# A change to a kernel

A Trainium2 kernel in Tile. Each change is traced through the code before it is run; then its result is given, and at the end why.

## The inputs

From the reference program:

~~~python
D_MODEL = 1024
BATCH = 1
SEQ = 1024
DEPTH = 2
N_META = 16
ATT_HEAD_DIM = 64
ATT_HEADS = D_MODEL // ATT_HEAD_DIM
ATT_KV_HEADS = ATT_HEADS // 8
ATT_WIDTH = ATT_HEADS * ATT_HEAD_DIM
ATT_KV_WIDTH = ATT_KV_HEADS * ATT_HEAD_DIM
WINDOW = 128
ATT_BLOCK = 128
ROT_DIM = ATT_HEAD_DIM // 4
ROPE_THETA = 500000.0
M_HEADS = 4
M_V_DIM = D_MODEL // M_HEADS
M_QK_DIM = M_V_DIM // 2
M_WIDTH = M_HEADS * M_V_DIM
M_QK_WIDTH = M_HEADS * M_QK_DIM
CHUNK = 64
CONV_K = 4
MIX_WIDTH = ATT_WIDTH + M_WIDTH
SPLIT_SIZES = (ATT_WIDTH, ATT_KV_WIDTH, ATT_KV_WIDTH, ATT_WIDTH,
               M_QK_WIDTH, M_QK_WIDTH, M_WIDTH, M_HEADS, M_HEADS, M_WIDTH, M_WIDTH)
IN_WIDTH = sum(SPLIT_SIZES)
EPS = 1e-6
NEG = -1e30
kernel_name = "hymba_swa_sink_mlstm_hybrid"
_drawn_inputs = setup_inputs
def setup_inputs(seed: int = 0) -> dict:
    key = jax.random.key(seed)
    ks = jax.random.split(key, 13)
    f32 = jnp.float32
    n = lambda k, shape, s: jax.random.normal(k, shape, f32) * s
    return {
        "x": n(ks[0], (BATCH, SEQ, D_MODEL), 1.0),
        "meta": n(ks[1], (N_META, D_MODEL), 1.0),
        "norm_g": 1.0 + n(ks[2], (DEPTH, D_MODEL), 0.02),
        "w_in": n(ks[3], (DEPTH, D_MODEL, IN_WIDTH), D_MODEL ** -0.5),
        "attn_q_norm_g": 1.0 + n(ks[4], (DEPTH, ATT_HEAD_DIM), 0.02),
        "attn_k_norm_g": 1.0 + n(ks[5], (DEPTH, ATT_HEAD_DIM), 0.02),
        "attn_sink": n(ks[6], (DEPTH, ATT_HEADS), 0.5),
        "mlstm_conv_w": n(ks[7], (DEPTH, CONV_K, 2 * M_QK_WIDTH), CONV_K ** -0.5),
        "mlstm_conv_b": n(ks[8], (DEPTH, 2 * M_QK_WIDTH), 0.02),
        "mlstm_b_i": n(ks[9], (DEPTH, M_HEADS), 0.1),
        "mlstm_b_f": jnp.linspace(3.0, 6.0, M_HEADS, dtype=f32)[None, :] + n(ks[10], (DEPTH, M_HEADS), 0.1),
        "mlstm_out_norm_g": 1.0 + n(ks[11], (DEPTH, M_WIDTH), 0.02),
        "w_out": n(ks[12], (DEPTH, MIX_WIDTH, D_MODEL), 0.5 * MIX_WIDTH ** -0.5),
    }
def setup_inputs(seed=0):
    import zlib
    import numpy as np
    out = dict(_drawn_inputs(seed))
    spreads = {}
    factors = {'norm_g': 8.0,
     'attn_q_norm_g': 8.0,
     'attn_k_norm_g': 8.0,
     'attn_sink': 8.0,
     'mlstm_conv_b': 48.505,
     'mlstm_b_i': 64.0,
     'mlstm_out_norm_g': 8.0}
    for name, (base, spread) in spreads.items():
        noise = np.random.default_rng([zlib.crc32(name.encode()), seed]).standard_normal(out[name].shape)
        drawn = base * np.exp(spread * noise) if base else spread * noise
        out[name] = __import__('jax').numpy.asarray(drawn.astype(out[name].dtype))
    for name, factor in factors.items():
        out[name] = (out[name] * factor).astype(out[name].dtype)
    return out
~~~

## The kernel

This version passes the check below. Parts that the changes do not touch are left out, as marked.

~~~python
import math
from contextlib import ExitStack
import numpy as np
import concourse.bacc as bacc
import concourse.bass as bass
import concourse.tile as tile
from concourse import mybir
from concourse.bass_utils import run_bass_kernel_spmd
F32 = mybir.dt.float32
F32R = mybir.dt.float32r
U32 = mybir.dt.uint32
AF = mybir.ActivationFunctionType
ALU = mybir.AluOpType
N_META, SEQ, D = 16, 1024, 1024
L = N_META + SEQ
DEPTH = 2
HEADS, KV, DH = 16, 2, 64
MH, MQK, MV = 4, 128, 256
EPS = 1e-6
NEG = -1e30
THETA = 500000.0
IN_WIDTH = 6408
C_AQ, C_AK, C_AG, C_MQ, C_MK, C_MV, C_MI, C_MO, C_MG = (
    0, 1024, 1280, 2304, 2816, 3328, 4352, 4360, 5384)
TT = [(0, 16)] + [(16 + 128 * i, 128) for i in range(8)]
CH = [(0, 272, range(0, 3)), (272, 384, range(3, 6)), (656, 384, range(6, 9))]
NR = 36
UW = 1152
NPAIR = 8
# ... lines 30 to 51 left out
def build(ctx, tc, I, O):
    nc = tc.nc
    ve, sc, gp, pe, sy = nc.vector, nc.scalar, nc.gpsimd, nc.tensor, nc.sync
    in_order = [False]
    def pin(ins):
        return tc.keep_in_program_order(ins) if in_order[0] else ins
    PS = bass.MemoryType.PSUM
    cp = ctx.enter_context(tc.tile_pool(name="const", bufs=1))
    big = ctx.enter_context(tc.tile_pool(name="big", bufs=1))
    sm = ctx.enter_context(tc.tile_pool(name="small", bufs=1))
    up = ctx.enter_context(tc.tile_pool(name="units", bufs=16))
    tp_ = ctx.enter_context(tc.tile_pool(name="t384", bufs=5))
    ptp = ctx.enter_context(tc.tile_pool(name="p512", bufs=4))
    wkp = ctx.enter_context(tc.tile_pool(name="work", bufs=5))
    rawp = ctx.enter_context(tc.tile_pool(name="raw", bufs=2))
    dr = ctx.enter_context(tc.tile_pool(name="scratch", bufs=1, space=bass.MemoryType.DRAM))
    pj = ctx.enter_context(tc.tile_pool(name="pj", bufs=2, space=PS))
# ... lines 69 to 71 left out
    def banks(*pools):
        stage[0].close()
        stage[0] = ExitStack()
        for name, n in pools:
            bp[name] = stage[0].enter_context(
                tc.tile_pool(name=name, bufs=n, space=PS, reuse_waits="tile"))
    def bank(tag):
        return bp[tag].tile([128, 512], F32, name=tag)
    WORK = (("pt", 2), ("pss", 2), ("po", 2))
    banks(*WORK)
    H = big.tile([128, 16, L], F32R, name="H")
    HM = big.tile([128, 8, 48], F32R, name="HM")
    RING = big.tile([128, NPAIR, 2, 2, 264], F32R, name="RING")
    ring_i = [0]
    x1 = dr.tile([L, D], F32, name="x1")
    em = dr.tile([2, NR, 128], F32, name="em")
    spool = dr.tile([16, 128, L], F32, name="spool")
    class Rot:
        def __init__(self, views):
            self.v, self.i = views, 0
        def __call__(self):
            v = self.v[self.i % len(self.v)]
            self.i += 1
            return v
    def unit(dt=F32):
        return up.tile([128, UW], dt, name="u")
    def t384(n=384):
        return tp_.tile([128, 384], F32, name="t")[:, :n]
    def p512(dt, n=512):
        return ptp.tile([128, 516], dt, name="p512")[:, :n]
    def w1k(dt=F32):
        return wkp.tile([128, 272], dt, name="w1k")
    cst = cp.tile([128, 166], F32, name="cst")
    sy.dma_start(cst, I["cst"])
    ident = cst[:, 0:128]
    nhalf = cst[:, 128:164]
    hrow = cst[:, 164:166]
    mask = cp.tile([128, 256], F32, name="mask")
    neg = cp.tile([128, 1], F32, name="neg")
    ve.memset(neg, NEG)
    kcs = cp.tile([128, 2, 9, 8], F32, name="kcs")
    tri = cp.tile([128, 128], F32, name="tri")
    ptm = [cp.tile([128, 128], F32R, name=f"ptm{i}") for i in range(2)]
    ptm_i = [0]
    def wpair(segs, kt, raw=None):
        eng = gp if raw is None else ve
        if raw is None:
            raw = rawp.tile([128, 2, 264], F32, name="raw")
# ... lines 120 to 122 left out
        for src, c0, n in segs:
# ... lines 124 to 126 left out
        hi, lo = pair[:, 0, :, 0:o], pair[:, 1, :, 0:o]
        sc.activation(hi, raw[:, :, 0:o], AF.Copy)
        eng.tensor_tensor(lo, raw[:, :, 0:o], hi, op=ALU.subtract)
        return pair
    def wgroup(l, segs, raws=(None,) * 4):
        w = I["w_in"][l]
        ps = [wpair([(w, c, n) for c, n in segs], 2 * i, raws[i]) for i in range(4)]
        return [(ps[k // 2][:, 0, k % 2], ps[k // 2][:, 1, k % 2]) for k in range(8)]
    def wout(l, k, c0, i):
        raw = rawp.tile([128, 2, 264], F32, name="raw").rearrange("p a b -> p (a b)")[:, 0:512]
        pair = RING[:, ring_i[0] % NPAIR]
        ring_i[0] += 1
        sy.dma_start(raw, I["w_out"][l][k * 128:(k + 1) * 128, c0:c0 + 512])
        hi, lo = [pair[:, a].rearrange("p a b -> p (a b)")[:, 0:512] for a in range(2)]
        sc.activation(hi, raw, AF.Copy)
        (ve if i % 3 == 2 else gp).tensor_tensor(lo, raw, hi, op=ALU.subtract)
        return hi, lo
    def mm3(out, pairs):
        n = len(pairs) * 3
        i = 0
        for (ah, al), (bh, bl) in pairs:
            for a, b in ((ah, bh), (ah, bl), (al, bh)):
                pin(pe.matmul(out, a, b, start=(i == 0), stop=(i == n - 1)))
                i += 1
    def fold(ps, n):
        a = w1k()
        sc.activation(a[:16, :n], ps[32:48, :n], AF.Copy)
        ve.tensor_tensor(a[:16, :n], ps[:16, :n], a[:16, :n], op=ALU.add)
        return a
    def projT(wg, co, t0, n):
        ps = bank("pj")
        mm3(ps[:, :n], [((wh[:, co:co + 128], wl[:, co:co + 128]),
                         (H[:, k, t0:t0 + n], H[:, 8 + k, t0:t0 + n]))
                        for k, (wh, wl) in enumerate(wg)])
        return ps
    def projN(wg, t, ncol):
        t0, p = TT[t]
        ps = bank("pj")
# ... lines 165 to 174 left out
    def mm3_parts(out, pairs, parts):
        n = len(pairs)
        def part(a, e):
            for k in range(a, e):
                (ah, al), (bh, bl) = pairs[k]()
                for i, (x, y) in enumerate(((ah, bh), (ah, bl), (al, bh))):
                    pin(pe.matmul(out(), x, y, start=(k + i == 0), stop=(k == n - 1 and i == 2)))
        return [lambda a=n * i // parts, e=n * (i + 1) // parts: part(a, e) for i in range(parts)]
    def chain(tasks, f):
        last = tasks[-1]
        return tasks[:-1] + [lambda: (last(), f())]
    def projT_parts(wgf, co, t0, n, done):
        box = []
        def out():
            if not box:
                box.append(bank("pj"))
            return box[0][:, :n]
        def pair(k):
            wh, wl = wgf()[k]
            return (wh[:, co:co + 128], wl[:, co:co + 128]), (H[:, k, t0:t0 + n], H[:, 8 + k, t0:t0 + n])
        return chain(mm3_parts(out, [lambda k=k: pair(k) for k in range(8)], 4 if n > 300 else 3),
                     lambda: done(box[0]))
    def projN_parts(wgf, ts, ncol, done):
        if ts[0] == 0:
            return [lambda: done(projN(wgf(), 0, ncol))]
        box = []
        out = []
        def dst(i, p):
            if not box:
                box.append(bank("pj"))
            return box[0][:p, ncol * i:ncol * i + ncol]
        def pair(k, t0, p):
            wh, wl = wgf()[k]
            return (H[:, k, t0:t0 + p], H[:, 8 + k, t0:t0 + p]), (wh[:, 0:ncol], wl[:, 0:ncol])
        for i, t in enumerate(ts):
            t0, p = TT[t]
            out += mm3_parts(lambda i=i, p=p: dst(i, p), [lambda k=k, t0=t0, p=p: pair(k, t0, p) for k in range(8)], 3)
        return chain(out, lambda: done(box[0]))
    def weave(fg, bg):
        done = 0
        for i, f in enumerate(fg):
            f()
            upto = (i + 1) * len(bg) // len(fg)
            for g in bg[done:upto]:
                g()
            done = upto
    def norm_tile(t, xh, ssq_ap, gbc):
        t0, p = TT[t]
        v = sm.tile([128, 2], F32, name="nv", bufs=2)
# ... lines 224 to 243 left out
    def load_g(l):
        out = []
        for i in range(4):
            g = w1k()
            sy.dma_start(g[:, 0:256], I["norm_g"][l, 256 * i:256 * i + 256].partition_broadcast(128))
            out.append(g)
        return out
    def load_tile(t):
        t0, p = TT[t]
        xt = unit()
        sy.dma_start(xt[:p, 0:D], I["meta"] if t == 0 else I["x"][t0 - 16:t0 + 112, :])
        return xt
    def first_norm(t, xt, G):
        t0, p = TT[t]
        st = sm.tile([128, 2], F32, name="nst", bufs=2)
        xg = []
        for i in range(2):
            j = bank("pss") if i else bank("po")
            sc.activation(j[:p, :], xt[:p, 512 * i:512 * i + 512], AF.Square, accum_out=st[:p, i:i + 1])
            y = p512(F32)
            gp.tensor_tensor(y[:p, :], xt[:p, 512 * i:512 * i + 512], G[:p, 512 * i:512 * i + 512], op=ALU.mult)
            xg.append(y)
        norm_tile(t, xg, st[:p, 0:2], None)
    snk = cp.tile([128, 2, HEADS], F32, name="snk")
    qrt = cp.tile([128, 4, 9, 8], F32, name="qrt")
    gb = cp.tile([128, 2, 8], F32, name="gb")
    cw = cp.tile([128, 2, 48], F32, name="cw")
    def load_rows():
        rows = w1k()[0:96, 0:128]
        for l in range(DEPTH):
            r0 = 48 * l
            sy.dma_start(rows[r0:r0 + 32, :], I["mlstm_conv_w"][l].rearrange("k (j p) -> (k j) p", p=128))
            sy.dma_start(rows[r0 + 32:r0 + 40, :], I["mlstm_conv_b"][l].rearrange("(j p) -> j p", p=128))
            sy.dma_start(rows[r0 + 40:r0 + 48, :], I["mlstm_out_norm_g"][l].rearrange("(j p) -> j p", p=128))
        return rows
    def parameters():
        sy.dma_start(tri, I["tri"])
        for l in range(DEPTH):
            sy.dma_start(snk[:, l, :], I["attn_sink"][l].partition_broadcast(128))
            sy.dma_start(gb[:, l, 0:4], I["mlstm_b_i"][l].partition_broadcast(128))
            sy.dma_start(gb[:, l, 4:8], I["mlstm_b_f"][l].partition_broadcast(128))
    def parameters2(rows):
        p0 = bank("po")
        pin(pe.transpose(p0[:, 0:96], rows, ident[0:96, 0:96]))
        p0v = p0[:, 0:96].rearrange("p (l c) -> p l c", l=2)
        ve.tensor_scalar(cw[:, :, 0:40], p0v[:, :, 0:40], 0.5, None, ALU.mult)
        ve.tensor_copy(cw[:, :, 40:48], p0v[:, :, 40:48])
        for t in ptm:
            ve.tensor_scalar(t, ident, 0.0, None, ALU.mult)
    for l in range(DEPTH):
        last = l == DEPTH - 1
        first_q = 1 if last else 0
        Ks = [unit(F32R) for _ in range(2)]
        AV = unit(F32R)[:, 0:896].rearrange("p (t c) -> p t c", t=7)
        DV = unit(F32R)[:, 0:896].rearrange("p (t c) -> p t c", t=7)
        VM = sm.tile([128, 2, 2, 128], F32R, name="VM")
        KR = unit()[:, :].rearrange("p (t c) -> p t c", t=9)
        VR = unit()[:, :].rearrange("p (t c) -> p t c", t=9)
        SS = []
        blk = [0, 0]
        def k_chain(kg, ta, tb):
            nt = tb - ta
            X = unit()
            ssk = sm.tile([128, 2, 10], F32, name="ssk", bufs=2)
            KQ = X[:, 0:nt * 128]
            kr = KR[:, ta:tb, :]
            flat = kr.rearrange("p t c -> p (t c)")
            sc.activation(KQ, flat, AF.Square)
            sq, rk = ssk[:, 0, 0:2 * nt], ssk[:, 1, 0:2 * nt]
            ve.tensor_reduce(sq, KQ.rearrange("p (a c) -> p a c", c=64), axis=mybir.AxisListType.X, op=ALU.add)
            ve.tensor_scalar(sq, sq, 1.0 / DH, EPS, ALU.mult, ALU.add)
            gp.tensor_tensor(rk, sq, nhalf[:, 0:2 * nt], op=ALU.pow)
            k4 = kr.rearrange("p t (v c) -> p t v c", v=2)
            shp = [128, nt, 2, 64]
            ve.tensor_tensor(k4, k4, rk.rearrange("p (t v c) -> p t v c", t=nt, c=1).to_broadcast(shp), op=ALU.mult)
            ve.tensor_tensor(k4, k4, kg[:, 0:64].rearrange("p (a b c) -> p a b c", a=1, b=1).to_broadcast(shp),
                             op=ALU.mult)
            rope(ve, k4, X[:, 640:1152], [kcs[:, 0, ta:tb], kcs[:, 1, ta:tb]] * 2, nt, 2)
            k5 = k4[:, :, :, 16:64]
            ve.tensor_tensor(k5, k5, kg[:, 80:128].rearrange("p (a b c) -> p a b c", a=1, b=1)
                             .to_broadcast([128, nt, 2, 48]), op=ALU.mult)
        def rope(eng, x4, tmp, cs, nt, nh):
            n = nt * nh * 8
            p = x4.shape[0]
            tm = [tmp[:p, n * i:n * i + n].rearrange("p (t v c) -> p t v c", t=nt, v=nh) for i in range(2)]
            cb = [c.rearrange("p t (v c) -> p t v c", v=1).to_broadcast([p, nt, nh, 8]) for c in cs]
            x1, x2 = x4[:, :, :, 0:8], x4[:, :, :, 8:16]
            eng.tensor_tensor(tm[0], x2, cb[1], op=ALU.mult)
            eng.tensor_tensor(tm[1], x1, cb[3], op=ALU.mult)
            eng.tensor_tensor(x1, x1, cb[0], op=ALU.mult)
            eng.tensor_tensor(x2, x2, cb[2], op=ALU.mult)
            eng.tensor_tensor(x1, x1, tm[0], op=ALU.subtract)
            eng.tensor_tensor(x2, x2, tm[1], op=ALU.add)
        def k_stacks(kv, g):
            s0 = 64 * kv
            def put(src, c0, n):
                for d in (s0, 64 - s0):
                    hi, lo = [T[d:d + 64, 576 * g:576 * g + 576].rearrange("p (a c) -> p a c", a=4)[:, :, c0:c0 + n]
                              for T in Ks]
                    if d == s0:
                        own = hi
                    sc.activation(hi, src, AF.Copy)
                    ve.tensor_tensor(lo, src, own, op=ALU.subtract)
            ps = bank("pj")
            pin(pe.transpose(ps[:, 0:16], KR[:16, 0, :], ident[:16, :16]))
            put(ps[s0:s0 + 64, 0:16].rearrange("p (a c) -> p a c", a=1).to_broadcast([64, 4, 16]), 0, 16)
            ps = bank("pj")
            for i in range(4):
                pin(pe.transpose(ps[:, 128 * i:128 * i + 128], KR[:, 4 * g + 1 + i, :], ident))
            put(ps[s0:s0 + 64, 0:512].rearrange("p (a c) -> p a c", a=4), 16, 128)
        def v_stacks(kv, g):
            w = slice(64 * kv, 64 * kv + 64)
            def put(T, src, eng):
                sc.activation(T[:, :, 0:64], src, AF.Copy)
                eng.tensor_tensor(T[:, :, 64:128], src, T[:, :, 0:64], op=ALU.subtract)
            a, e = (1, 5) if g == 0 else (5, 8)
            put(AV[:, a - 1:e - 1], VR[:, a:e, w], gp)
            a, e = (2, 5) if g == 0 else (5, 9)
            d = w1k()[:, 0:64 * (e - a)].rearrange("p (t c) -> p t c", c=64)
            gp.tensor_tensor(d, VR[:, a:e, w], VR[:, a - 1:e - 1, w], op=ALU.subtract)
            put(DV[:, a - 2:e - 2], d, gp)
        def v_meta():
            x = w1k()[0:64, 0:128]
            for i in range(4):
                sy.dma_start(x[16 * i:16 * i + 16], VR[:16, 0])
            vs = x.rearrange("p (v c) -> p v c", v=2)
            for h in range(2):
                hi, lo = [VM[0:64, :, h, c:c + 64] for c in (0, 64)]
                sc.activation(hi, vs, AF.Copy, scale=hrow[0:64, h:h + 1])
                ve.scalar_tensor_tensor(lo, vs, hrow[0:64, h:h + 1], hi, ALU.mult, ALU.subtract)
        def kv_tasks():
            if l == 0:
                xt = {0: load_tile(0)}
                G = unit()
                sy.dma_start(G[:, 0:D], I["norm_g"][0].partition_broadcast(128))
                xt[1], xt[2] = load_tile(1), load_tile(2)
            if l == 0:
                ws = [unit() for _ in range(2)]
                wg = wgroup(l, [(C_AK, 256)],
                            [ws[i // 2][:, 528 * (i % 2):528 * (i % 2) + 528].rearrange("p (a b) -> p a b", a=2)
# ... lines 384 to 398 left out
            for i, (c, o) in enumerate(((0, 64), (1, 72), (0, 72), (1, 64))):
                gp.tensor_tensor(qrt[:, i], kcs[:, c], kg[:, o:o + 8].rearrange("p (a c) -> p a c", a=1)
                                 .to_broadcast([128, 9, 8]), op=ALU.mult)
            ve.memset(KR[:, 0, :], 0.0)
            for i in range(4):
                ve.tensor_scalar(VM[:, i // 2, i % 2, :], ident, 0.0, None, ALU.mult)
            for t, (t0, p) in enumerate(TT):
                if l == 0 and t + 2 < 9:
                    first_norm(t + 2, xt[t + 2], G)
                ps = projN(wg, t, 256)
                ve.tensor_copy(KR[:p, t, :], ps[:p, 0:128])
                sc.activation(VR[:p, t, :], ps[:p, 128:256], AF.Copy, scale=0.5)
                if t == 0:
                    v_meta()
                if t == 5:
                    k_chain(kg, 0, 5)
            k_chain(kg, 5, 9)
            if l == 0:
                parameters2(rows)
        def q_tasks(m, wgf, st):
            def batch(x4, nt, a, p, r, T):
                ve.tensor_tensor(x4, x4, r.rearrange("p t (v c) -> p t v c", c=1).to_broadcast([p, nt, 4, 64]),
                                 op=ALU.mult)
                rope(ve, x4, T, [qrt[:p, i, a:a + nt] for i in range(4)], nt, 4)
            def finish(ts, ps):
                t, n = ts[-1], 256 * len(ts)
                p = TT[t][1]
                if ts[0] in (first_q, 1, 5):
                    st["X", t > 4] = unit()
                    if "ss" not in st or t > 4:
                        st["T"] = t384()
                        st["ss"] = sm.tile([128, 2, 5, 4], F32, name="ssq_", bufs=2)
                    if t == 0:
                        ve.memset(st["ss"][:, 0, 4], 1.0)
                        st["XM"] = w1k()[:16, 0:256]
                ss = st["ss"]
                i = (ts[0] - 1) % 4 if t else 4
                x = st["XM"] if t == 0 else st["X", t > 4][:, 256 * i:256 * i + n]
                sq = t384(256)[:p] if t == 0 else ps[:p, 0:n]
                sc.activation(x, ps[:p, 0:n], AF.Copy)
                sc.activation(sq, ps[:p, 0:n], AF.Square)
                ve.tensor_reduce(ss[:p, 0, i:i + len(ts)], sq.rearrange("p (a c) -> p a c", c=64),
                                 axis=mybir.AxisListType.X, op=ALU.add)
                if t not in (4, 8):
                    return
                n = 5 if t == 4 and first_q == 0 else 4
                ve.tensor_scalar(ss[:, 0, 0:n], ss[:, 0, 0:n], 64.0 * EPS, None, ALU.add)
                gp.tensor_tensor(ss[:, 1, 0:n], ss[:, 0, 0:n],
                                 nhalf[:, 0:4 * n].rearrange("p (t v) -> p t v", v=4), op=ALU.pow)
                x4 = st["X", t > 4][:, 0:1024].rearrange("p (t v c) -> p t v c", t=4, v=4)
                batch(x4, 4, t - 3, 128, ss[:, 1, 0:4], st["T"])
                if n == 5:
                    batch(st["XM"].rearrange("p (t v c) -> p t v c", t=1, v=4), 1, 0, 16, ss[:16, 1, 4:5], st["T"])
            tl = ([[0]] if first_q == 0 else []) + [[1, 2], [3, 4], [5, 6], [7, 8]]
            return [x for ts in tl for x in projN_parts(wgf, ts, 256, lambda ps, ts=ts: finish(ts, ps))]
        def q_stacks(j, g):
            st, qs = A[j], A[j]["q"]
            c0 = 128 * (j % 2)
            U = unit(F32R)
            st["Q", g] = U
            def put(Q, ps, n):
                Q = Q.rearrange("p (h c) -> p h c", h=2)
                sc.activation(Q[0:64, 0], ps[0:64, 0:n], AF.Copy)
                sc.activation(Q[64:128, 1], ps[64:128, 0:n], AF.Copy)
                ve.tensor_tensor(Q[64:128, 0], ps[0:64, 0:n], Q[0:64, 0], op=ALU.subtract)
                ve.tensor_tensor(Q[0:64, 1], ps[64:128, 0:n], Q[64:128, 1], op=ALU.subtract)
            if g == 0 and first_q == 0:
                pm_ = bank("pj")
                pin(pe.transpose(pm_[:, 0:16], qs["XM"][:, c0:c0 + 128], ident[:16, :16]))
                put(U[:, 1024:1056], pm_, 16)
            ps = bank("pj")
            X = qs["X", g == 1]
            for i in range(4):
                pin(pe.transpose(ps[:, 128 * i:128 * i + 128], X[:, 256 * i + c0:256 * i + c0 + 128], ident))
            put(U[:, 0:1024], ps, 512)
        def g_tasks(j, wgf, co, st):
            def chunk_parts(c):
                a, n, _ = CH[c]
                e = a + n
                a = N_META if (c == 0 and last) else a
                def finish(ps):
                    if c == 0:
                        st["G"] = unit()
                    th = t384(e - a)
                    sc.activation(th, ps[:, :e - a], AF.Tanh, scale=0.5)
                    ve.scalar_tensor_tensor(st["G"][:, a:e], th, 1.0, ps[:, :e - a], ALU.add, ALU.mult)
                return projT_parts(wgf, co, a, e - a, finish)
            return [x for c in range(3) for x in chunk_parts(c)]
        def gate_store(k, y, g, a, e):
            gp.tensor_tensor(y[:, a:e], y[:, a:e], g, op=ALU.mult)
            if k < 14:
                sy.dma_start(spool[k, :, a:e], y[:, a:e])
        def cols(S, o, step, n):
            return bass.AP(tensor=S.tensor, offset=o, ap=[[1024, 128], [step, 2], [1, n]])
        def att_tasks(j, st):
            kv = j // 4
            live = {}
            def s1(b):
                t0, p = TT[b]
                S = SS[blk[0] % 2]
                if st.setdefault("S", 0) < 2:
                    ve.tensor_copy(cols(S, 1, 783, 1), snk[:, l, 2 * j:2 * j + 2].rearrange("p (h c) -> p h c", c=1))
                st["S"] += 1
                blk[0] += 1
                k0, kn, o = (0, 16, 128) if b == 0 else (0, 144, 128) if b == 1 else (16 + (b - 2) * 144, 272, 0)
                for h in range(2):
                    U = st["Q", b > 4]
                    i = (b - 1) % 4
                    lq = U[:, 1024 + 16 * h:1040 + 16 * h] if b == 0 else U[:, 512 * h + 128 * i:512 * h + 128 * i + 128]
                    for i in range(2):
                        pin(pe.matmul(S[:p, h, o + 2 - 2 * h:o + 2 - 2 * h + kn], lq, Ks[i][:, k0:k0 + kn],
                                  start=(i == 0), stop=(i == 1)))
                band = cols(S, 2, 654, 128)
                if b == 0:
                    ve.memset(band[:p], NEG)
                    mk = mask[:p, 128:144].bitcast(U32).rearrange("p (a c) -> p a c", a=1).to_broadcast([p, 2, 16])
                    ve.copy_predicated(cols(S, 130, 510, 16)[:p], mk,
                                       neg[:p].rearrange("p (a c) -> p a c", a=1).to_broadcast([p, 2, 16]))
                else:
                    if b == 1:
                        ve.memset(cols(S, 2, 510, 128), NEG)
                    ve.copy_predicated(band, mask.bitcast(U32).rearrange("p (h c) -> p h c", h=2),
                                       cols(S, 146, 366, 128))
                mx = sm.tile([128, 3, 2], F32, name="mx", bufs=4)
                P = tp_.tile([128, 384], F32, name="t")
                ve.tensor_reduce(mx[:p, 0], cols(S, 1, 639, 145)[:p], axis=mybir.AxisListType.X, op=ALU.max,
                                 negate=True)
                for h in range(2):
                    sc.activation(P[:p, 145 * h:145 * h + 145], S[:p, h, 1 + 127 * h:146 + 127 * h], AF.Exp,
                                  bias=mx[:p, 0, h:h + 1], accum_out=mx[:p, 1, h:h + 1])
                ve.reciprocal(mx[:p, 2], mx[:p, 1])
                Pn = P[:p, 1:289].rearrange("p (h c) -> p h c", h=2)
                ve.tensor_tensor(Pn, Pn, mx[:p, 2].rearrange("p (h c) -> p h c", c=1).to_broadcast([p, 2, 144]),
                                 op=ALU.mult)
                live[b] = P, S
            def s2(b):
                p = TT[b][1]
                P, S = live.pop(b)
                X = bank("px")
                HL = OW = None
                pm = ptm[blk[1] % 2]
                blk[1] += 1
                tm = S[0:32, 0, 288:288 + p]
                pin(pe.transpose(tm, P[:p, 129:161], ident[:p, :p]))
                sc.activation(pm[0:32, 0:p], tm, AF.Copy)
                ve.tensor_tensor(pm[32:64, 0:p], tm, pm[0:32, 0:p], op=ALU.subtract)
                if b > 0:
                    for h in range(2):
                        pin(pe.transpose(X[:, 128 * h:128 * h + 128], P[:, 1 + 160 * h:129 + 160 * h], ident))
                    HL = p512(F32R)
                    sc.activation(HL[:, 0:256], X[:, 0:256], AF.Copy)
                    ve.tensor_tensor(HL[:, 256:512], X[:, 0:256], HL[:, 0:256], op=ALU.subtract)
                if b > 1:
                    OW = p512(F32R)
                    gp.affine_select(OW, HL, [[0, 4], [1, 128]], ALU.is_ge, 0.0, base=0, channel_multiplier=-1)
                live[b] = X, pm, HL, OW
            def s3(b):
                t0, p = TT[b]
                X, pm, HL, OW = live.pop(b)
                G = st["G"]
                O = X[:, 256:512]
                prods = [(VM[:, kv, h, :], pm[:, 0:p], O[:, p * h:p * h + p]) for h in range(2)]
                if b > 0:
                    prods = [(AV[:, max(b - 2, 0)], HL[:, c:c + 256], O) for c in (0, 256)] + prods
                if b > 1:
                    prods += [(DV[:, b - 2], OW[:, c:c + 256], O) for c in (0, 256)]
                for i, (V, R, o) in enumerate(prods):
                    pin(pe.matmul(o, V, R, start=(b == 0 or i == 0), stop=(b == 0 or i == len(prods) - 1)))
                up = w1k()
                sc.activation(up[0:64, 0:2 * p], O[64:128, 0:2 * p], AF.Copy)
                y = w1k()
                for h in range(2):
                    ve.tensor_tensor(y[64 * h:64 * h + 64, :p], O[0:64, p * h:p * h + p],
                                     up[0:64, p * h:p * h + p], op=ALU.add)
                gp.tensor_tensor(G[:, t0:t0 + p], G[:, t0:t0 + p], y[:, 0:p], op=ALU.mult)
                for t0, n, tiles in CH:
                    if b == tiles[-1]:
                        a = N_META if (t0 == 0 and last) else t0
                        sy.dma_start(spool[j, :, a:t0 + n], G[:, a:t0 + n])
            return [(b, s1, s2, s3) for b in range(first_q, 9)]
        GT = sm.tile([128, 2, 9, 4], F32, name="GT")
        TK = sm.tile([128, 4, NR], F32, name="TK")
        AC = sm.tile([128, NR], F32, name="AC")
        LNS = -0.5 * math.log(MQK)
        def gates(GR):
            zf = GT[:, 1].rearrange("p t h -> p (t h)")
            li = GT[:, 0].rearrange("p t h -> p (t h)")
            e = sm.tile([128, NR], F32, name="ge")
            lf = sm.tile([128, NR], F32, name="glf")
            sc.activation(e, zf, AF.Abs)
            sc.activation(e, e, AF.Exp, scale=-1.0)
            sc.activation(e, e, AF.Ln, bias=1.0)
            ve.scalar_tensor_tensor(lf, zf, 0.0, e, ALU.min, ALU.subtract)
            ps = bank("po")
            pin(pe.transpose(ps[:NR, 0:128], li, ident))
            pin(pe.transpose(ps[:NR, 128:256], lf, ident))
            LF, B, U, CU, T4, nMt = [GR[:NR, 128 * i:128 * i + 128] for i in range(6)]
            ve.tensor_copy(LF, ps[:NR, 128:256])
            ve.tensor_tensor_scan(B, LF, LF, 0.0, ALU.add, ALU.bypass)
            ve.tensor_tensor(U, ps[:NR, 0:128], B, op=ALU.subtract)
            ve.tensor_tensor_scan(CU, U, U, -3e38, ALU.max, ALU.max)
            p1 = bank("po")
            pin(pe.transpose(p1[0:1, 0:NR], CU[:, 127:128], ident[:NR, :NR]))
            pin(pe.transpose(p1[0:1, 64:64 + NR], B[:, 127:128], ident[:NR, :NR]))
            rw = sm.tile([1, 3, 9, 4], F32, name="rw")
            ve.tensor_copy(rw[:, 0], p1[0:1, 0:NR].rearrange("p (t h) -> p t h", h=4))
# ... lines 605 to 612 left out
            cols = sm.tile([NR, 4], F32, name="gcols")
# ... lines 614 to 631 left out
        def v_units(st):
            if "V" in st:
                return
            Vm = sm.tile([16, 258], F32, name="Vm")
            Vu = [unit()[:, 0:1032].rearrange("p (t c) -> p t c", t=4) for _ in range(2)]
            st["V"] = lambda t: Vm if t == 0 else Vu[(t - 1) // 4][:, (t - 1) % 4]
            for T in [Vm[:, :]] + [u[:, t, :] for u in Vu for t in range(4)]:
                ve.memset(T[:, 256:257], 1.0)
                ve.memset(T[:, 257:258], 0.0)
        def v_tasks(h, wgf, st):
            def tile_task(t):
                p = TT[t][1]
                if t == 0:
                    v_units(st)
                ps = projN(wgf(), t, 256)
                sc.activation(st["V"](t)[:p, 0:256], ps[:p, 0:256], AF.Copy)
            return [lambda t=t: tile_task(t) for t in range(9)]
        def v_parts(h, wgf, st):
            def finish(t, ps):
                p = TT[t][1]
                if t == 0:
                    v_units(st)
                    ve.memset(GT[:, 0], NEG)
                    ve.memset(GT[:, 1], 100.0)
                sc.activation(st["V"](t)[:p, 0:256], ps[:p, 0:256], AF.Copy)
                ve.tensor_tensor(GT[:p, :, t, :], ps[:p, 256:264].rearrange("p (g h) -> p g h", g=2),
                                 gb[:p, l, :].rearrange("p (g h) -> p g h", g=2), op=ALU.add)
            return [x for t in range(9) for x in projN_parts(wgf, [t], 264, lambda ps, t=t: finish(t, ps))]
        def conv_tasks(h, wgf, st):
            def chunk_task(which, c):
                tj = which * 4 + h
                wcol = lambda i: cw[:, l, 8 * i + tj:8 * i + tj + 1]
                if c == 0:
                    st["qk"[which]] = unit()[:, :L]
                    st["raw"] = unit()
                    gp.memset(st["raw"][:, 0:3], 0.0)
                out, RAW = st["qk"[which]], st["raw"]
                t0, n, _ = CH[c]
                ps = projT(wgf(), 128 * which, t0, n)
                sc.activation(RAW[:, 3 + t0:3 + t0 + n], ps[:, :n], AF.Copy)
                z = t384(n)
                ve.tensor_scalar(z, RAW[:, t0:t0 + n], wcol(0), cw[:, l, 32 + tj:33 + tj],
                                 ALU.mult, ALU.add)
                for i in range(1, 4):
                    ve.scalar_tensor_tensor(z, RAW[:, t0 + i:t0 + i + n], wcol(i), z, ALU.mult, ALU.add)
                th = t384(n)
                sc.activation(th, z, AF.Tanh)
                ve.scalar_tensor_tensor(out[:, t0:t0 + n], th, 1.0, z, ALU.add, ALU.mult)
            return [lambda w=w, c=c: chunk_task(w, c) for w in range(2) for c in range(3)]
        def mo_tasks(u, wgf, st, held=None):
            def chunk_task(c):
                a, n, _ = CH[c]
# ... lines 684 to 703 left out
        def m_tasks(h, st):
            live = {}
            def begin():
                EB = unit()[:, :].rearrange("p (c t) -> p c t", c=9)
                st["EB"] = EB
                sy.dma_start(EB, em[l].rearrange("(c h) t -> h c t", h=4)[h].partition_broadcast(128))
                gp.tensor_tensor(EB, EB, tri.rearrange("p (a t) -> p a t", a=1).to_broadcast([128, 9, 128]),
                                 op=ALU.add)
                st["Y"] = [unit() for _ in range(2)]
            def mm_split(out, a, b):
                for i, (x, y) in enumerate(((a[0], b[0]), (a[0], b[1]), (a[1], b[0]))):
                    pin(pe.matmul(out, x, y, start=(i == 0), stop=(i == 2)))
            def sa(c):
# ... lines 717 to 721 left out
                KQ, VV = p512(F32R), p512(F32R, 516)
                V = VV[:p, 0:258], VV[:p, 258:516]
# ... lines 724 to 749 left out
                DR = w1k(F32R)
# ... lines 751 to 754 left out
            def split_state(c):
                ch, cl = Cr[c % 2]
                sc.activation(ch, Cb[c % 3], AF.Copy)
                gp.tensor_tensor(cl, Cb[c % 3], ch, op=ALU.subtract)
            def sb(c):
# ... lines 760 to 775 left out
                s4 = sm.tile([128, 4], F32, name="s4", bufs=4)
# ... lines 777 to 780 left out
                ve.tensor_scalar(s4[:p, 1:2], s4[:p, 1:2], s4[:p, 0:1], s4[:p, 0:1], ALU.mult, ALU.mult)
                ve.tensor_scalar(s4[:p, 1:2], s4[:p, 1:2], MV * EPS, None, ALU.add)
                gp.tensor_tensor(s4[:p, 2:3], s4[:p, 1:2], nhalf[:p, 0:1], op=ALU.pow)
                ve.tensor_scalar(s4[:p, 2:3], s4[:p, 2:3], s4[:p, 0:1], math.sqrt(MV) * 0.25,
                                 ALU.mult, ALU.mult)
                ve.tensor_scalar(num[:p, 0:256], num[:p, 0:256], s4[:p, 2:3], None, ALU.mult)
                live[c] = num
            def sc_(c):
                if c < first_q:
                    return
                t0, p = TT[c]
                hs = live.pop(c)
                ph = bank("pt")
                for f in range(2):
                    pin(pe.transpose(ph[:, 128 * f:128 * f + p], hs[:p, 128 * f:128 * f + 128], ident[:p, :p]))
                for f in range(2):
                    u = 2 * h + f
                    sc.activation(st["Y"][f][:, t0:t0 + p], ph[:, 128 * f:128 * f + p], AF.Copy,
                                  scale=cw[:, l, 40 + u:41 + u])
            out = [begin]
            for c in range(11):
                if c < 9:
                    out.append(lambda c=c: sa(c))
                if 0 <= c - 1 < 9:
                    out.append(lambda c=c - 1: sb(c))
                if 0 <= c - 2 < 9:
                    out.append(lambda c=c - 2: sc_(c))
            return out
        A = [{} for _ in range(8)]
        M = [{} for _ in range(4)]
        def group(segs):
            box = {}
            def get():
                if "w" not in box:
                    box["w"] = wgroup(l, segs)
                return box["w"]
            return get
        QQ = [{} for _ in range(4)]
# ... lines 819 to 823 left out
        wc = [group([(C_MQ + 128 * h, 128), (C_MK + 128 * h, 128)]) for h in range(4)]
        wo = [group([(C_MO + 128 * u, 128), (C_MG + 128 * u, 128)]) for u in range(8)]
        kv_tasks()
        in_order[0] = True
        fq = q_tasks(0, wq[0], QQ[0])
        n0 = len(fq) - 24
        at = {n0 + 6: [lambda: k_stacks(0, 0), lambda: v_stacks(0, 0)],
              n0 + 18: [lambda: q_stacks(0, 0), lambda: k_stacks(0, 1), lambda: v_stacks(0, 1)]}
        for i, f in enumerate(fq):
            for g in at.get(i, ()):
                g()
            f()
        banks(("S", 1), ("px", 2))
        SS[:] = [bp["S"].tile([128, 2, 512], F32, name=f"S{i}") for i in range(2)]
        steps = [(j, *x) for j in range(8) for x in att_tasks(j, A[j])]
        ns = len(steps) // 8
        def step(i):
            out = []
            if i < len(steps):
                j, b, s1, _, _ = steps[i]
                out.append(lambda: s1(b))
                if b == 3:
                    out.append(lambda: q_stacks(j, 1))
                if b == 6 and j < 7:
                    out.append(lambda: q_stacks(j + 1, 0))
                if (j, b) == (3, 7):
                    out.append(lambda: k_stacks(1, 0))
                if (j, b) == (4, 1):
                    out.append(lambda: k_stacks(1, 1))
            if 0 <= i - 1 < len(steps):
                j1, b1, _, s2, _ = steps[i - 1]
                out.append(lambda: s2(b1))
            if 0 <= i - 2 < len(steps):
                j2, b2, _, _, s3 = steps[i - 2]
                out.append(lambda: s3(b2))
                if (j2, b2) == (3, 5):
                    out.append(lambda: v_stacks(1, 0))
                if (j2, b2) == (3, 8):
                    out.append(lambda: v_stacks(1, 1))
            return out
        for j in range(8):
            if j % 2 == 0:
                fg = g_tasks(j, wg[j // 2], 0, A[j]) + g_tasks(j + 1, wg[j // 2], 128, A[j + 1])
                nxt = wq[j // 2 + 1] if j < 6 else wv[0]
            elif j < 7:
                fg = q_tasks(j // 2 + 1, wq[j // 2 + 1], QQ[j // 2 + 1])
                nxt = wg[j // 2 + 1]
            else:
                v_units(M[0])
                M[0]["GR"] = unit()
                ve.memset(M[0]["GR"][:, 0:1], 0.0)
                fg = v_parts(0, wv[0], M[0])
                nxt = wc[0]
            if j == 0:
                wg[0]()
            fg.insert(len(fg) // 4, nxt)
            weave(fg, [x for i in range(j * ns, j * ns + ns) for x in step(i)])
        cv = conv_tasks(0, wc[0], M[0])
        weave(cv[:1], step(8 * ns) + step(8 * ns + 1))
        in_order[0] = False
        banks(*WORK)
        gates(M[0]["GR"])
        for f in cv[1:]:
            f()
        CX, CR = unit(), unit(F32R)
# ... lines 889 to 902 left out
        order = list(range(0, 12)) + [14, 15, 12, 13]
        s0 = N_META if last else 0
        ylo = {}
        for i, k in enumerate(order):
            ylo[k] = unit(F32R)
            for c, (t0, n, _) in enumerate(CH):
                a = s0 if c == 0 else t0
                if k < 14:
                    y = p512(F32, t0 + n - a) if (i + c) % 2 else t384(t0 + n - a)
                    sy.dma_start(y, spool[k, :, a:t0 + n])
                else:
                    y = ym[k - 14][:, a:t0 + n]
                hi = H[:, k, a:t0 + n]
                sc.activation(hi, y, AF.Copy)
                if a == 0:
                    sc.activation(ylo[k][:, L:L + 32], y[:, 0:32], AF.Copy)
                    gp.tensor_tensor(ylo[k][:, L + 32:L + 48], y[:, 0:16], ylo[k][:, L:L + 16], op=ALU.subtract)
                eng = gp if i % 3 == 2 else ve
                eng.tensor_tensor(ylo[k][:, a:t0 + n], y, hi, op=ALU.subtract)
        if not last:
            ssq = sm.tile([128, 9, 2], F32, name="ssq")
            gbc = load_g(l + 1)
        pools = ["pj", "pss", "po"]
        nb = 0
        for grp in (range(first_q, 5), range(5, 9)):
            for hf in range(2):
                c0 = 512 * hf
# ... lines 930 to 976 left out
_INS = ("x", "meta", "norm_g", "w_in", "attn_q_norm_g", "attn_k_norm_g", "attn_sink",
        "mlstm_conv_w", "mlstm_conv_b", "mlstm_b_i", "mlstm_b_f", "mlstm_out_norm_g", "w_out")
def kernel(**inputs):
# ... lines 980 to 983 left out
    I = {k: nc.dram_tensor(f"in_{k}_dram", v.shape, mybir.dt.from_np(v.dtype), kind="ExternalInput").ap()
         for k, v in arrs.items()}
    O = {"out": nc.dram_tensor("out_0_dram", (SEQ, D), F32, kind="ExternalOutput").ap()}
# ... lines 987 to 993 left out
~~~

## The check

Each version is built for the chip and then run in the instruction-level simulator with its race detector on. The run must end, and the outputs must be finite and agree with the reference within bounds. A version can fail by a data race, a semaphore race, a deadlock, NaN or inf, wrong values, a read of memory that it has not written, or a refusal by the build. The simulator fills memory that was never written with NaN and refuses most reads of bytes that still belong to an earlier tile. Tile gives a tile its slot at its first write; tiles of one tag take their slots in the order in which the code first writes them, while other ready work may be reordered; a deadlock over slots is found when the kernel is built. The race detector takes semaphore waits and drains, with what follows from them, as order. Queue order serves between TensorE's matmuls and transposes, except in the row-tile case below; on another engine it does not order a compute instruction's write after an earlier compute instruction's read, whatever the distance. It also counts as data races, when nothing orders them, two engines on one PSUM bank and 32-partition quadrant, reads included; two matmuls from different row tiles of one tiling mode into one bank and quadrant; and two Pool instructions in which different Q7 cores both read or both write the same 16 partitions, the cores being counted from each operand's start partition. A wait on an engine's compute instruction covers its earlier compute instructions. Most reads of SBUF or PSUM bytes last written under another tensor's name are refused, padding included.

## Change 1, to the kernel above

~~~diff
--- before.py
+++ after.py
@@ -299,6 +299,7 @@
         VM = sm.tile([128, 2, 2, 128], F32R, name="VM")
         KR = unit()[:, :].rearrange("p (t c) -> p t c", t=9)
         VR = unit()[:, :].rearrange("p (t c) -> p t c", t=9)
+        KT = unit()[:, :].rearrange("p (a c) -> p a c", a=8)
         SS = []
         blk = [0, 0]
         def k_chain(kg, ta, tb):
@@ -334,23 +335,25 @@
             eng.tensor_tensor(x2, x2, cb[2], op=ALU.mult)
             eng.tensor_tensor(x1, x1, tm[0], op=ALU.subtract)
             eng.tensor_tensor(x2, x2, tm[1], op=ALU.add)
+        def k_turn(g):
+            if g == 0:
+                ps = bank("po")
+                pin(pe.transpose(ps[:, 0:16], KR[:16, 0, :], ident[:16, :16]))
+                sc.activation(KT[:, :, 0:16], ps[:, 0:16].rearrange("p (a c) -> p a c", a=1)
+                              .to_broadcast([128, 8, 16]), AF.Copy)
+            ps = bank("pt")
+            for i in range(4):
+                pin(pe.transpose(ps[:, 128 * i:128 * i + 128], KR[:, 4 * g + 1 + i, :], ident))
+            sc.activation(KT[:, 4 * g:4 * g + 4, 16:144], ps[:, 0:512].rearrange("p (a c) -> p a c", a=4), AF.Copy)
         def k_stacks(kv, g):
             s0 = 64 * kv
-            def put(src, c0, n):
-                for d in (s0, 64 - s0):
-                    hi, lo = [T[d:d + 64, 576 * g:576 * g + 576].rearrange("p (a c) -> p a c", a=4)[:, :, c0:c0 + n]
-                              for T in Ks]
-                    if d == s0:
-                        own = hi
-                    sc.activation(hi, src, AF.Copy)
-                    ve.tensor_tensor(lo, src, own, op=ALU.subtract)
-            ps = bank("pj")
-            pin(pe.transpose(ps[:, 0:16], KR[:16, 0, :], ident[:16, :16]))
-            put(ps[s0:s0 + 64, 0:16].rearrange("p (a c) -> p a c", a=1).to_broadcast([64, 4, 16]), 0, 16)
-            ps = bank("pj")
-            for i in range(4):
-                pin(pe.transpose(ps[:, 128 * i:128 * i + 128], KR[:, 4 * g + 1 + i, :], ident))
-            put(ps[s0:s0 + 64, 0:512].rearrange("p (a c) -> p a c", a=4), 16, 128)
+            src = KT[s0:s0 + 64, 4 * g:4 * g + 4].rearrange("p a c -> p (a c)")
+            for d in (s0, 64 - s0):
+                hi, lo = [T[d:d + 64, 576 * g:576 * g + 576] for T in Ks]
+                if d == s0:
+                    own = hi
+                sc.activation(hi, src, AF.Copy)
+                ve.tensor_tensor(lo, src, own, op=ALU.subtract)
         def v_stacks(kv, g):
             w = slice(64 * kv, 64 * kv + 64)
             def put(T, src, eng):
@@ -416,10 +419,10 @@
             if l == 0:
                 parameters2(rows)
         def q_tasks(m, wgf, st):
-            def batch(x4, nt, a, p, r, T):
-                ve.tensor_tensor(x4, x4, r.rearrange("p t (v c) -> p t v c", c=1).to_broadcast([p, nt, 4, 64]),
-                                 op=ALU.mult)
-                rope(ve, x4, T, [qrt[:p, i, a:a + nt] for i in range(4)], nt, 4)
+            def batch(eng, x4, nt, a, p, r, T):
+                eng.tensor_tensor(x4, x4, r.rearrange("p t (v c) -> p t v c", c=1).to_broadcast([p, nt, 4, 64]),
+                                  op=ALU.mult)
+                rope(eng, x4, T, [qrt[:p, i, a:a + nt] for i in range(4)], nt, 4)
             def finish(ts, ps):
                 t, n = ts[-1], 256 * len(ts)
                 p = TT[t][1]
@@ -446,31 +449,31 @@
                 gp.tensor_tensor(ss[:, 1, 0:n], ss[:, 0, 0:n],
                                  nhalf[:, 0:4 * n].rearrange("p (t v) -> p t v", v=4), op=ALU.pow)
                 x4 = st["X", t > 4][:, 0:1024].rearrange("p (t v c) -> p t v c", t=4, v=4)
-                batch(x4, 4, t - 3, 128, ss[:, 1, 0:4], st["T"])
+                batch(ve, x4, 4, t - 3, 128, ss[:, 1, 0:4], st["T"])
                 if n == 5:
-                    batch(st["XM"].rearrange("p (t v c) -> p t v c", t=1, v=4), 1, 0, 16, ss[:16, 1, 4:5], st["T"])
+                    batch(gp, st["XM"].rearrange("p (t v c) -> p t v c", t=1, v=4), 1, 0, 16, ss[:16, 1, 4:5],
+                          st["T"][:, 256:384])
             tl = ([[0]] if first_q == 0 else []) + [[1, 2], [3, 4], [5, 6], [7, 8]]
             return [x for ts in tl for x in projN_parts(wgf, ts, 256, lambda ps, ts=ts: finish(ts, ps))]
-        def q_stacks(j, g):
-            st, qs = A[j], A[j]["q"]
+        def q_put(Q, ps, n):
+            Q = Q.rearrange("p (h c) -> p h c", h=2)
+            sc.activation(Q[0:64, 0], ps[0:64, 0:n], AF.Copy)
+            sc.activation(Q[64:128, 1], ps[64:128, 0:n], AF.Copy)
+            ve.tensor_tensor(Q[64:128, 0], ps[0:64, 0:n], Q[0:64, 0], op=ALU.subtract)
+            ve.tensor_tensor(Q[0:64, 1], ps[64:128, 0:n], Q[64:128, 1], op=ALU.subtract)
+        def q_stacks(j, g, tag="pj"):
             c0 = 128 * (j % 2)
             U = unit(F32R)
-            st["Q", g] = U
-            def put(Q, ps, n):
-                Q = Q.rearrange("p (h c) -> p h c", h=2)
-                sc.activation(Q[0:64, 0], ps[0:64, 0:n], AF.Copy)
-                sc.activation(Q[64:128, 1], ps[64:128, 0:n], AF.Copy)
-                ve.tensor_tensor(Q[64:128, 0], ps[0:64, 0:n], Q[0:64, 0], op=ALU.subtract)
-                ve.tensor_tensor(Q[0:64, 1], ps[64:128, 0:n], Q[64:128, 1], op=ALU.subtract)
-            if g == 0 and first_q == 0:
-                pm_ = bank("pj")
-                pin(pe.transpose(pm_[:, 0:16], qs["XM"][:, c0:c0 + 128], ident[:16, :16]))
-                put(U[:, 1024:1056], pm_, 16)
-            ps = bank("pj")
-            X = qs["X", g == 1]
+            A[j]["Q", g] = U
+            ps = bank(tag)
+            X = A[j]["q"]["X", g == 1]
             for i in range(4):
                 pin(pe.transpose(ps[:, 128 * i:128 * i + 128], X[:, 256 * i + c0:256 * i + c0 + 128], ident))
-            put(U[:, 0:1024], ps, 512)
+            q_put(U[:, 0:1024], ps, 512)
+        def q_meta(j, ps):
+            c0 = 128 * (j % 2)
+            pin(pe.transpose(ps[:, 0:16], A[j]["q"]["XM"][:, c0:c0 + 128], ident[:16, :16]))
+            q_put(A[j]["Q", 0][:, 1024:1056], ps, 16)
         def g_tasks(j, wgf, co, st):
             def chunk_parts(c):
                 a, n, _ = CH[c]
@@ -496,9 +499,6 @@
             def s1(b):
                 t0, p = TT[b]
                 S = SS[blk[0] % 2]
-                if st.setdefault("S", 0) < 2:
-                    ve.tensor_copy(cols(S, 1, 783, 1), snk[:, l, 2 * j:2 * j + 2].rearrange("p (h c) -> p h c", c=1))
-                st["S"] += 1
                 blk[0] += 1
                 k0, kn, o = (0, 16, 128) if b == 0 else (0, 144, 128) if b == 1 else (16 + (b - 2) * 144, 272, 0)
                 for h in range(2):
@@ -508,6 +508,9 @@
                     for i in range(2):
                         pin(pe.matmul(S[:p, h, o + 2 - 2 * h:o + 2 - 2 * h + kn], lq, Ks[i][:, k0:k0 + kn],
                                   start=(i == 0), stop=(i == 1)))
+                if st.setdefault("S", 0) < 2:
+                    ve.tensor_copy(cols(S, 1, 783, 1), snk[:, l, 2 * j:2 * j + 2].rearrange("p (h c) -> p h c", c=1))
+                st["S"] += 1
                 band = cols(S, 2, 654, 128)
                 if b == 0:
                     ve.memset(band[:p], NEG)
@@ -530,15 +533,15 @@
                 Pn = P[:p, 1:289].rearrange("p (h c) -> p h c", h=2)
                 ve.tensor_tensor(Pn, Pn, mx[:p, 2].rearrange("p (h c) -> p h c", c=1).to_broadcast([p, 2, 144]),
                                  op=ALU.mult)
-                live[b] = P, S
+                live[b] = P
             def s2(b):
                 p = TT[b][1]
-                P, S = live.pop(b)
-                X = bank("px")
+                P = live.pop(b)
+                X = bank("T")
                 HL = OW = None
                 pm = ptm[blk[1] % 2]
                 blk[1] += 1
-                tm = S[0:32, 0, 288:288 + p]
+                tm = X[0:32, 256:256 + p]
                 pin(pe.transpose(tm, P[:p, 129:161], ident[:p, :p]))
                 sc.activation(pm[0:32, 0:p], tm, AF.Copy)
                 ve.tensor_tensor(pm[32:64, 0:p], tm, pm[0:32, 0:p], op=ALU.subtract)
@@ -551,12 +554,14 @@
                 if b > 1:
                     OW = p512(F32R)
                     gp.affine_select(OW, HL, [[0, 4], [1, 128]], ALU.is_ge, 0.0, base=0, channel_multiplier=-1)
-                live[b] = X, pm, HL, OW
+                live[b] = pm, HL, OW
+                if b == 8 and j < 7 and first_q == 0:
+                    q_meta(j + 1, X[:, 384:400])
             def s3(b):
                 t0, p = TT[b]
-                X, pm, HL, OW = live.pop(b)
+                pm, HL, OW = live.pop(b)
                 G = st["G"]
-                O = X[:, 256:512]
+                O = bank("O")[:, 0:256]
                 prods = [(VM[:, kv, h, :], pm[:, 0:p], O[:, p * h:p * h + p]) for h in range(2)]
                 if b > 0:
                     prods = [(AV[:, max(b - 2, 0)], HL[:, c:c + 256], O) for c in (0, 256)] + prods
@@ -827,13 +832,14 @@
         in_order[0] = True
         fq = q_tasks(0, wq[0], QQ[0])
         n0 = len(fq) - 24
-        at = {n0 + 6: [lambda: k_stacks(0, 0), lambda: v_stacks(0, 0)],
-              n0 + 18: [lambda: q_stacks(0, 0), lambda: k_stacks(0, 1), lambda: v_stacks(0, 1)]}
+        at = {n0 + 6: [lambda: k_turn(0), lambda: k_stacks(0, 0), lambda: v_stacks(0, 0)],
+              n0 + 15: [lambda: k_turn(1), lambda: k_stacks(0, 1), lambda: v_stacks(0, 1)],
+              n0 + 21: [lambda: q_stacks(0, 0, "pss")] + ([lambda: q_meta(0, bank("po"))] if first_q == 0 else [])}
         for i, f in enumerate(fq):
             for g in at.get(i, ()):
                 g()
             f()
-        banks(("S", 1), ("px", 2))
+        banks(("S", 1), ("T", 1), ("O", 1))
         SS[:] = [bp["S"].tile([128, 2, 512], F32, name=f"S{i}") for i in range(2)]
         steps = [(j, *x) for j in range(8) for x in att_tasks(j, A[j])]
         ns = len(steps) // 8
@@ -842,11 +848,7 @@
             if i < len(steps):
                 j, b, s1, _, _ = steps[i]
                 out.append(lambda: s1(b))
-                if b == 3:
-                    out.append(lambda: q_stacks(j, 1))
-                if b == 6 and j < 7:
-                    out.append(lambda: q_stacks(j + 1, 0))
-                if (j, b) == (3, 7):
+                if (j, b) == (3, 6):
                     out.append(lambda: k_stacks(1, 0))
                 if (j, b) == (4, 1):
                     out.append(lambda: k_stacks(1, 1))
@@ -876,7 +878,10 @@
                 nxt = wc[0]
             if j == 0:
                 wg[0]()
-            fg.insert(len(fg) // 4, nxt)
+            at = {0: (9, 20), 1: (9, 21), 7: (10, None)}[7 if j == 7 else j % 2]
+            for i, x in ((at[1], lambda j=j: q_stacks(j + 1, 0)), (at[0], lambda j=j: q_stacks(j, 1)), (5, nxt)):
+                if i is not None:
+                    fg.insert(i + len(fg) % 2 if j % 2 and j < 7 else i, x)
             weave(fg, [x for i in range(j * ns, j * ns + ns) for x in step(i)])
         cv = conv_tasks(0, wc[0], M[0])
         weave(cv[:1], step(8 * ns) + step(8 * ns + 1))
~~~

### Trace

1. Hunks in order.
 - `KT`: a new "u" tile, 128x1152, viewed 8x144.
 - `k_turn(g)`: transposes KR through "po" and "pt" into KT. `k_stacks` now reads KT from SBUF instead of "pj".
 - `batch` takes an engine: Pool for the 16-row XM, scratch `st["T"][:, 256:384]`.
 - `q_stacks` is split: columns 0:1024 stay there, and columns 1024:1056 move to `q_meta`.
 - The `snk` copy in `s1` moves behind the score matmuls.
 - `s2` takes bank "T" with `tm` at columns 256..; at b == 8 it calls `q_meta(j + 1, X[:, 384:400])`. `s3` takes bank "O".
 - The prologue `at` table is changed. PSUM pools become S, T, O. `q_stacks` calls leave `step` and enter `fg`. `k_stacks(1, 0)` moves to (3, 6).

2. PSUM space. "pj" has 2 banks. `S0` and `S1` are 4096 bytes per partition each, so 4 banks. "T" and "O" take 1 each. The total is 8 of 8, as "S" plus two "px" made before. That fits.

3. KT writers. `k_turn(0)` fills KT[:, :, 0:16] for all 8 groups, then KT[:, 0:4, 16:144]. `k_stacks(0, 0)` reads KT[0:64, 0:4], both parts written. `k_turn(1)` at n0 + 15 fills KT[:, 4:8, 16:144] before `k_stacks(0, 1)` in the same entry. KR tiles 5 to 8 are needed there, and `kv_tasks()` runs `k_chain(kg, 5, 9)` earlier. The flattened src has 576 columns, matching the destination slice. For VectorE, lo starts at partition d while src starts at s0. With s0 = 0 and d = 64, src and own both start at 0, so the two SBUF inputs share a quadrant. Closed by `own = hi` under `if d == s0`.

4. Does the moved `snk` copy collide with the matmuls? It writes elements 1 and 784. With o = 0 and kn = 272, h = 0 fills 2..273 and h = 1 fills 512..783; with o = 128 and kn = 144 they fill 130..273 and 640..783. Neither element is hit. The reduce reads 1..145 and 640..784 after the copy in program order, on the same tile, so Tile orders them.

5. Bank T. For b = 2, transposes fill 0:256, `tm` fills [0:32, 256:384], and at b = 8 the meta query fills 384:400. Nothing in T accumulates, so a cleared `has_written` bit costs nothing; the Trainium skill's PSUM page says a `first_mm` clears bits, not data. T's readers are the copies and subtracts in `s2` and `q_put`. None waits on a later TensorE instruction except through p512 slots: HL and OW of b and b + 1 make 4 of 4, and `s3(b)` in step b + 2 comes before `s2(b + 2)` in step b + 3. No cycle there.

6. Bank O. For b > 0 the first product spans 256 columns with start, and the rest add; for b = 0 each product has start and stop. It is freed by `up` and the two `y` adds, which need nothing later from TensorE. Closed.

7. XM on Pool: `rope` needs n = 1*4*8 = 32 columns per scratch, so 64 of 128. XM, qrt and ss operands are SBUF at partitions 0..15, one Q7 core. Legal. `ss[:, 1]` is made by Pool over 128 partitions, and the read of 16 uses the core that wrote them.

8. Who writes `U[:, 1024:1056]` before it is read? The only reader outside `q_put` is `s1`: `lq = U[:, 1024 + 16 * h:1040 + 16 * h] if b == 0`. In layer 0 `first_q` is 0, so b = 0 exists for every j and ns = 9.
 For j = 0: `at[n0 + 21]` runs `q_stacks(0, 0, "pss")` and then `q_meta(0, bank("po"))`. XM is finished when t = 4 finishes at n0 + 12. Written before step 0, so fine.

9. For j = 1: `q_stacks(1, 0)` is inserted in the j = 0 weave and writes only `U[:, 0:1024]`. The meta columns come from `q_meta(1, ...)` inside `s2` with b = 8 and j = 0. When does that call run? `steps[8]` is (0, 8) and `steps[9]` is (1, 0). `s2` of `steps[i - 1]` runs in `step(i)`, so `s2(8)` of j = 0 sits in `step(9)`.
 In `step(9)` the list is built by `out.append(lambda: s1(b))` first, for (1, 0), and then `out.append(lambda: s2(b1))`, for (0, 8). `weave` calls `for g in bg[done:upto]: g()` in list order, and `step(9)` opens the j = 1 weave. So `s1(0)` of head pair 1 emits its matmuls on `U[:, 1024:1040]` and `U[:, 1040:1056]` before `q_meta(1)` emits a single write of them.

10. Could something else close this? Could Tile reorder it? Dependencies follow traced order: the read comes first, so the later `q_put` write is held behind it. TensorE is moreover pinned, since `in_order[0] = True`. `U` is a fresh `unit(F32R)` per call, so an earlier head's meta columns belong to an earlier tile. Before the change, `put(U[:, 1024:1056], pm_, 16)` stood inside `q_stacks` and preceded every `s1(0)`; that write was what made the read good. The suspicion stands: at j = 1, b = 0 the matmul reads bytes this tile has never had written, in a slot that other "u" tiles used in `kv_tasks`.

11. Does the build stop earlier? Counting "u" slots: Ks 2, AV, DV, KR, VR, KT make 7. Late in j = 0, add X 2, Q(0,0), Q(0,1), Q(1,0), G 2, giving 14 of 16. In j = 1: 7, old X 2, new X up to 2, Q(1,0), Q(1,1), G(1) and a draining G(0) give about 15; old X goes after `q_stacks(1, 1)`, before Q(2,0). No cycle over slots shows. `fg` for j = 0 holds 22 tasks, so index 20 is valid. The odd fg has 25, and `finish([3, 4])` is done at task 13, before the entry near 22. Some of the assignments to `A[j]["q"]` lie in unprinted lines.

12. Weighing: the build looks sound, and PSUM, T, O, KT and `snk` close. The read of `U[:, 1024:1056]` ahead of `q_meta(j + 1)` occurs for j = 1 on every schedule, in layer 0. The simulator should meet it as a read of unwritten bytes, or bytes still another tile's, before NaN or a wrong value reaches an output. The forecast is a refused read.

Verdict before the run: it reads memory that it has not written, or goes out of bounds (chance of passing: 4 in 100).

### Result

The version read memory that it had not written, or went out of bounds.

~~~text
RuntimeError: Attempt to read data for sbuf tensor u_1521 (id: 158) accessed memory that's uninitialized
~~~

## Trying a fix

Step 9 found it: `u_1521` would be the `U` of `A[1]["Q", 0]`, whose columns 1024:1056 `s1(0)` reads in `step(9)` before `q_meta(1)`. The repair calls `q_meta` at b == 7, one step earlier, after `q_stacks(j + 1, 0)`, keeping the shared bank "T".

~~~diff
--- before.py
+++ after.py
@@ -556,5 +556,5 @@
                     gp.affine_select(OW, HL, [[0, 4], [1, 128]], ALU.is_ge, 0.0, base=0, channel_multiplier=-1)
                 live[b] = pm, HL, OW
-                if b == 8 and j < 7 and first_q == 0:
+                if b == 7 and j < 7 and first_q == 0:
                     q_meta(j + 1, X[:, 384:400])
             def s3(b):
~~~

`s2(7)` runs in the last step of head pair j's weave, before `s1(0)`. `q_stacks(j + 1, 0)` stands at entry 22 of 25 or 24 of 28; at most 25 background entries precede it, always before `s2(7)`, so `A[j + 1]["Q", 0]` exists. `XM` is finished by then. Columns 384:400 are free at b = 7, and no slot is added. The main risk is another fault that the refused read hid. Chance of passing: 85 in 100.

The patched version passed the check.

The run confirms that `q_meta(j + 1)` at b == 7 comes early enough. The patched version was not run on a chip. The patch cures the fault: one number moves, the meta columns are written before `s1(0)` reads them, and bank "T" and the split into `q_stacks` and `q_meta` stay. The forecast's positions hold for layer 0, the only layer that calls `q_meta`. The lines that assign `A[j]["q"]` are left out, so the argument that `XM` is finished by then rests partly on them; the passing run agrees with it.

## Why change 1 failed

By the check's statement, a version can fail by a read of memory that it has not written, as this matmul's read of `U[:, 1024:1056]` is, and a write traced after the read is too late for it. Before the change, `put(U[:, 1024:1056], pm_, 16)` stood inside `q_stacks`, which `step(6)` called for pair 1, three steps before the read.

A chip would be harmed (not run): by the code, the matmul would take leftover SBUF contents as the meta rows' queries, giving wrong scores.

The trace in hindsight. The forecast was right, by the real cause. Step 9 decided it; step 10 added that a later write cannot serve an earlier read. The patched version bears this out by moving that one call.

Step 8 is false in one number: "XM is finished when t = 4 finishes at n0 + 12". With n0 = 1, the parts of [3, 4] occupy indices 7 to 12, so `finish` runs at n0 + 11. Nothing depends on it, since `q_meta(0, ...)` comes at n0 + 21.

Step 10's words on which tiles used the slot before were a guess. The result settles that the build completes, as step 11 expected. Its counts of live "u" tiles are too high, though: in the printed code `KR` is last read by `k_turn(1)` in the prologue, and `Q(0,0)` by `s1` at b = 4, so neither still holds a slot late in j = 0; its finding of no cycle does not suffer. No run showed a second fault.

To carry over. When a write is split out of a helper and hung on a later stage of a software pipeline, list the stages of the step where the next item begins: its first stage may be emitted before the previous item's later stage.
